# Hybrid retention and gated-LRU layer with conv-gated FFN for prompt and samples

A Trainium2 kernel in Tile, and a series of changes to it. Each change is traced through the code, then its result is given.

The kernel walks three token groups and, for each, runs the `w_in` projections, retention heads, LRU chains, the `w_out` projection, a seven-product block scheme for the two up projections, and `w_down`. Each fp32 weight block of `w_in`, `w_out`, the two up projections and `w_down` is split into an F32R high half and a low half in a `blk` tile of 1024 columns, drawn from a ring of `RING` = 8 slots, and each call of `mm3` accumulates three matmuls in PSUM. The first time a block is split (the second time for keys that `late` names), `parts` makes a DRAM tile `split[key]` and appends the store to `writes`; later fetches reload the split block from there. `write_out`, called at the end of `fetch`, issues a store once it is three fetches old, placed behind the latest weight load with `tc.issue_after`. Tile orders all engines and queues from the accesses it traces and lends each slot again after the tile's last traced access.

## The inputs

The reference program's inputs, by name, type and shape:

~~~text
x_prompt: float32 [1, 2048, 1024]
x_sample: float32 [8, 1, 1024]
c_prompt: float32 [1, 1024]
c_sample: float32 [8, 1024]
state_ret: float32 [1, 8, 4, 128, 128]
state_lru_h: float32 [1, 8, 512]
state_lru_conv: float32 [1, 8, 3, 512]
state_ffn_conv: float32 [1, 8, 2, 2816]
w_ada: float32 [1, 1024, 6144]
b_ada: float32 [1, 6144]
g_mix: float32 [1, 1024]
w_in: float32 [1, 1024, 3072]
conv_lru_w: float32 [1, 4, 512]
conv_lru_b: float32 [1, 512]
w_r: float32 [1, 8, 64, 64]
b_r: float32 [1, 512]
w_i: float32 [1, 8, 64, 64]
b_i: float32 [1, 512]
lam: float32 [1, 512]
w_out: float32 [1, 1024, 1024]
g_ffn: float32 [1, 1024]
w_up_conv: float32 [1, 1024, 2816]
w_up_gate: float32 [1, 1024, 2816]
conv_ffn_w: float32 [1, 3, 2816]
conv_ffn_b: float32 [1, 2816]
w_down: float32 [1, 2816, 1024]
g_final: float32 [1024]
~~~

## The kernel

This version passes the check below. Parts that the changes do not touch are left out, as marked.

~~~python
import math
from contextlib import ExitStack
import numpy as np
import concourse.bass as bass
import concourse.tile as tile
from concourse import mybir
from concourse._compat import with_exitstack
F32 = mybir.dt.float32
F32R = mybir.dt.float32r
BF16 = mybir.dt.bfloat16
AF = mybir.ActivationFunctionType
ALU = mybir.AluOpType
P = 128
D = 1024
KC = D // P
SEQ = 2048
NB = 8
PAST = 16384
H = 4
DFF = 2816
NFT = DFF // P
EPS = 1e-6
SCALE = P ** -0.5
LOOK, RAWS, RING = 4, 7, 8
HOW = "vmvmvmvm"
RATE = 0.25
WIDE, HASTE = 9, 200
SPLIT = (2, 5)
FIRST = 4
PM = 3
LAGB, LAG = 1, 2
GROUPS = [
    (0, 688, 0, (0, 344, 688)),
    (688, 680, 0, (0, 340, 680)),
    (1368, 680, NB, (0, 344, 688)),
]
TMAX = max(n + s for _, n, s, _ in GROUPS)
BMAX = max(b - a for _, _, _, e in GROUPS for a, b in zip(e, e[1:]))
NCOL = SEQ + NB
LOG_G = np.log((1.0 - 2.0 ** (-5.0 - np.arange(H))).astype(np.float32)).astype(np.float64)
GAM = [float(np.exp(v)) for v in LOG_G]
PRODUCTS = {"P1": ("A11", "b11", "x", True), "P5": ("S1", "t1", "z", True), "P6": ("S2", "t2", "x", False),
            "P2": ("A12", "b21", "y", True), "P7": ("S3", "t3", "x", False), "P3": ("S4", "b22", "z", False),
            "P4": ("A22", "t4", "x", False)}
LEFT = {v[0] for v in PRODUCTS.values()}
def chunks_of(gi):
    _, n, _, edges = GROUPS[gi]
    ends = [min(e, n) for e in edges]
    return [(c, min(P, e - c)) for s, e in zip(ends, ends[1:]) for c in range(s, e, P)]
WIDTHS = sorted({w for gi in range(len(GROUPS)) for _, w in chunks_of(gi)}, reverse=True)
C_ID, C_TRI, C_MS, C_EP, C_QM, C_SP, C_KD = 0, 128, 256, 260, 264, 280, 292
NCST = C_KD + H * len(WIDTHS)
# ... lines 53 to 75 left out
def hybrid_step(ctx: ExitStack, tc: tile.TileContext, I, O):
    nc = tc.nc
    V, S, G, T = nc.vector, nc.scalar, nc.gpsimd, nc.tensor
    con = ctx.enter_context(tc.tile_pool(name="con", bufs=1))
    rp = ctx.enter_context(tc.tile_pool(name="r", bufs=3))
    wp = ctx.enter_context(tc.tile_pool(name="w", bufs=RING))
    xp = ctx.enter_context(tc.tile_pool(name="x", bufs=9))
    fp = ctx.enter_context(tc.tile_pool(name="f", bufs=12))
    tp = ctx.enter_context(tc.tile_pool(name="t", bufs=10))
    sp = ctx.enter_context(tc.tile_pool(name="s", bufs=3))
    dp = ctx.enter_context(tc.tile_pool(name="d", bufs=1, space=bass.MemoryType.DRAM))
    pm = ctx.enter_context(tc.tile_pool(name="pm", bufs=PM, space=bass.MemoryType.PSUM))
    pt = ctx.enter_context(tc.tile_pool(name="pt", bufs=8 - PM, space=bass.MemoryType.PSUM))
    def ctile(cols, name, dt=F32):
        return con.tile([P, cols], dt, tag=name, name=name)
    def ttile(name):
        return tp.tile([P, BMAX + 4], F32, tag="t", name=name)
    def psm(name):
        return pm.tile([P, 512], F32, tag="m", name=name)
    def pst(name):
        return pt.tile([P, 512], F32, tag="t", name=name)
    def slot(name, dt=F32):
        return xp.tile([P, 4, TMAX], dt, tag="x", name=name)
    def raw(name):
        return rp.tile([P, 1024], F32, tag="r", name=name)
    def rtiny(name):
        return sp.tile([P, P], F32R, tag="wide", name=name, bufs=WIDE)
    def tiny(cols, name):
        if cols == P:
            return sp.tile([P, P], F32, tag="wide", name=name, bufs=WIDE)
        return sp.tile([P, cols], F32, tag=name, name=name, bufs=1 if cols > 32 or name[:3] == "sp_" else None)
    def rows(src, pat, **kw):
        return src.rearrange(pat, **kw)
    crow = tiny(P, "c_rows")
    nc.sync.dma_start(out=crow[0:8, :], in_=rows(I["c_prompt"], "b (k c) -> (b k) c", c=P))
    nc.sync.dma_start(out=crow[8:72, :], in_=rows(I["c_sample"], "b (k c) -> (b k) c", c=P))
    cst = ctile(NCST, "cst")
    S.dma_start(out=cst, in_=I["cst"])
# ... lines 114 to 141 left out
    def load_rows_dma(i, t_, queue):
        r = 0
        for ap, n in stage[i]:
            queue.dma_start(out=t_[r:r + n, :], in_=ap)
            r += n
        return t_
    def load_rows(i, t_):
        col = sum(n for g in stage[:i] for _, n in g)
        r = sum(n for _, n in stage[i])
        q = pst("rows_ps")
        T.transpose(q[:, 0:r], t_[0:r, :], ident[0:r, 0:r])
        S.activation(out=vec[:, col:col + r], in_=q[:, 0:r], func=AF.Copy)
# ... lines 154 to 173 left out
        d_ = tiny(4, "sp_d")
        V.tensor_scalar(out=d_, in0=t_, scalar1=1.0, scalar2=None, op0=ALU.add)
        V.reciprocal(d_, d_)
        V.tensor_scalar(out=t_, in0=t_, scalar1=-1.0, scalar2=1.0, op0=ALU.mult, op1=ALU.add)
        V.tensor_tensor(out=t_, in0=t_, in1=d_, op=ALU.mult)
        for _ in range(4):
            V.tensor_tensor(out=t_, in0=t_, in1=t_, op=ALU.mult)
        V.tensor_scalar(out=d_, in0=t_, scalar1=2.0, scalar2=None, op0=ALU.add)
        V.reciprocal(d_, d_)
        V.tensor_tensor(out=t_, in0=t_, in1=d_, op=ALU.mult)
        w2_ = tiny(4, "sp_w")
        V.tensor_tensor(out=w2_, in0=t_, in1=t_, op=ALU.mult)
        V.memset(d_, 1.0 / 17.0)
        for n in (15, 13, 11, 9, 7, 5, 3, 1):
            V.tensor_tensor(out=d_, in0=d_, in1=w2_, op=ALU.mult)
            V.tensor_scalar(out=d_, in0=d_, scalar1=1.0 / n, scalar2=None, op0=ALU.add)
        V.tensor_tensor(out=d_, in0=d_, in1=t_, op=ALU.mult)
        V.tensor_scalar(out=y_, in0=lam, scalar1=-1.0, scalar2=0.0, op0=ALU.mult, op1=ALU.max)
        V.scalar_tensor_tensor(out=y_, in0=d_, scalar=2.0, in1=y_, op0=ALU.mult, op1=ALU.add)
        V.tensor_scalar(out=sp2, in0=y_, scalar1=2.0, scalar2=None, op0=ALU.mult)
    wri = ctile(8 * P, "wri")
    G.memset(wri, 0.0)
    wriv = wri.rearrange("p (g t c) -> p g t c", g=2, t=4)
    for gi, nm in enumerate(("w_r", "w_i")):
        src = I[nm][0].rearrange("(t u) d e -> u d t e", u=2)
        for u in range(2):
            nc.gpsimd.dma_start(out=wriv[64 * u:64 * u + 64, gi, :, 64 * u:64 * u + 64], in_=src[u])
    for i in range(1, len(stage)):
        if i % 2:
            two = ttile("rows")
        vrows.append(load_rows_dma(i, two[:, P * ((i - 1) % 2):P * ((i - 1) % 2) + P], nc.gpsimd))
    oc = ctile(300, "oc")
    V.memset(oc, 0.0)
    o_h = oc[:, 0:4]
    o_lc = oc[:, 4:16].rearrange("p (k t) -> p k t", t=4)
    o_hs = oc[:, 16:48].rearrange("p (b t) -> p b t", t=4)
    o_ls = oc[:, 48:80].rearrange("p (b t) -> p b t", t=4)
    o_fp = oc[:, 80:124].rearrange("p (j t) -> p j t", t=NFT)
    o_fs = oc[:, 124:300].rearrange("p (b t) -> p b t", t=NFT)
    mod = ctile(48 * 9, "mod")
    modv = mod.rearrange("p (j k b) -> p j k b", k=KC, b=9)
    units = {}
    split = {}
    once = set()
    pairs = {}
    writes, last_load, fetched = [], [None], [0]
    def write_out(n):
        fetched[0] += 1
        while writes and writes[0][0] <= fetched[0] - n:
            _, dst, src = writes.pop(0)
            with tc.issue_after(last_load[0].ins):
                nc.sync.dma_start(out=dst, in_=src)
    def block():
        return wp.tile([P, 1024], F32R, tag="blk", name="wb")
    def rtile(name):
        return wp.tile([P, 512], F32, tag="raw", name=name, bufs=RAWS)
    def load_rows_of(kind, a, c):
        r_ = rtile("wr")
        last_load[0] = nc.sync.dma_start(out=r_, in_=I[kind][0, a:a + P, c:c + 512])
        return r_
    def load_cols_of(kind, a, h):
        r_ = rtile("wr")
        last_load[0] = nc.sync.dma_start(
            out=r_.rearrange("p (k c) -> p k c", c=P), in_=I[kind][0, 512 * h:512 * h + 512, a:a + P].rearrange("(k p) c -> p k c", p=P))
        return r_
    def late(key):
        kind, a = key[0], key[1]
        if kind == "w_in":
            t = a // P
            return t % 4 == 3 or t >= 16 and t % 4 == 2 or t < 16 and t % 4 == 0
        return kind == "w_out" and a % 512 >= 2 * P
    def parts(key, w, src=None, lo_on=G):
        if src is None:
            last_load[0] = nc.sync.dma_start(out=w.bitcast(F32), in_=split[key])
        else:
            S.activation(out=w[:, 0:512], in_=src, func=AF.Copy)
            lo_on.tensor_tensor(out=w[:, 512:1024], in0=src, in1=w[:, 0:512].bitcast(F32), op=ALU.subtract)
            nm = "_".join(str(v) for v in key)
            if late(key) and key not in once:
                once.add(key)
                return [w[:, 512 * i:512 * i + 512].rearrange("p (k c) -> p k c", c=P) for i in range(2)]
            split[key] = dp.tile([P, 1024], F32, tag=nm, name=nm)
            writes.append((fetched[0], split[key], w.bitcast(F32)))
        return [w[:, 512 * i:512 * i + 512].rearrange("p (k c) -> p k c", c=P) for i in range(2)]
    def fetch(key, r_=None, lo_on=G):
        kind, a = key[0], key[1]
        if kind == "ada01":
            src = I["w_ada"][0, key[2] * P:(key[2] + 1) * P, 0:2 * D].rearrange(
                "p (j c) -> p j c", j=2)[:, :, a * 512:(a + 1) * 512]
            if isinstance(r_, tuple):
                for j in range(2):
                    nc.sync.dma_start(out=r_[j], in_=src[:, j])
            else:
                nc.sync.dma_start(out=r_.rearrange("p (j c) -> p j c", j=2), in_=src)
                r_ = (r_[:, 0:512], r_[:, 512:1024])
            units[key] = [h[:, c:c + 256] for h in r_ for c in (0, 256)]
        elif kind == "w_ada":
            r_ = [load_rows_of(kind, key[2] * P, a * D + 512 * h) for h in range(2)]
            units[key] = [r_[h][:, c:c + 256] for h in range(2) for c in (0, 256)]
        elif kind in ("w_down", "w_out"):
            units[key] = parts(key, block(), None if key in split else load_rows_of(kind, a, 512 * key[2]), lo_on)
        elif kind == "w_in":
            both = []
            for h in range(2):
                r_ = None if key + (h,) in split else load_cols_of(kind, a, h)
                both.append(parts(key + (h,), block(), r_, lo_on))
            units[key] = [(both[k // 4][0][:, k % 4, :], both[k // 4][1][:, k % 4, :]) for k in range(KC)]
        else:
            fetch_operand(key, lo_on)
        write_out(3)
    def fetch_operand(key, lo_on):
        kind, i, nm = key
        if key in split:
            units[key] = parts(key, block())
            return
        pr = pairs.setdefault((kind, i), {})
        def A(n):
            if n not in pr:
                pr[n] = load_cols_of(kind, P * (2 * i + int(n[1]) - 1), int(n[2]) - 1)
            return pr[n]
        def total(n, x, y, op):
            pr[n] = rtile("ws")
            V.tensor_tensor(out=pr[n], in0=x, in1=y, op=op)
        if nm == "S1":
            total("S1", A("A21"), A("A22"), ALU.add)
            total("S2", pr["S1"], A("A11"), ALU.subtract)
        elif nm == "S2":
            total("S4", A("A12"), pr["S2"], ALU.subtract)
        elif nm == "S3":
            total("S3", A("A11"), A("A21"), ALU.subtract)
        units[key] = parts(key, block(), A(nm) if nm[0] == "A" else pr[nm], lo_on)
        if (i == 1 or i == 2 and kind == "w_up_conv") and nm in ("A11", "A12"):
            del pr[nm]
    def mm3(out, wh, wl, xh, xl, first, last, more=False):
        T.matmul(out, wh, xh, start=first, stop=False, skip_group_check=more)
        T.matmul(out, wh, xl, start=False, stop=False, skip_group_check=more)
        T.matmul(out, wl, xh, start=False, stop=last, skip_group_check=more)
    ada_ps = {}
    def ada_mm(j, k):
        if k == 0:
            ada_ps[j] = pst("ada")
        ada_acc(ada_ps[j], units.pop(("w_ada", j, k)), k)
        if k == KC - 1:
            ada_finish([(j, 0)], ada_ps[j])
    def ada_first(u, k):
        if k == 0:
            ada_ps[u] = pst("ada")
        ada_acc(ada_ps[u], units.pop(("ada01", u, k)), k)
        if k == KC - 1:
            ada_finish([(0, 4 * u), (1, 4 * u)], ada_ps[u])
    def ada_acc(ps, quarters, k):
        for i, w in enumerate(quarters):
            T.matmul(ps[32 * i:32 * i + 32, 0:256], cT[:, 32 * k:32 * k + 32], w,
                     start=(k == 0), stop=(k == KC - 1))
    def ada_finish(parts, ps):
        sb = rp.tile([P, 256], F32, tag="junk", name="ada_sb", bufs=1)
# ... lines 330 to 333 left out
        qv = q[:, 0:256].rearrange("p (h i b) -> p i h b", h=2, i=4)
        ni = 4 // len(parts)
        for n, (j, k0) in enumerate(parts):
            nk = 2 * ni
# ... lines 338 to 346 left out
    def advance(lst):
        while lst:
            try:
                next(lst[0])
                return True
            except StopIteration:
                lst.pop(0)
        return False
    def urgent(gen, offset=HASTE):
        while True:
            with tc.high_priority(offset=offset):
                try:
                    next(gen)
                except StopIteration:
                    return
            yield
    def drain(*lists):
        for lst in lists:
            while advance(lst):
                pass
    Sret = [None] * H
    fs = ctile(64, "fs")
    fsv = fs.rearrange("p (k b) -> p k b", b=NB)
    def fsplit(src, n, name, home=None):
        if home is not None:
            hi, lo = home
        else:
            hi = fp.tile([P, BMAX], F32R, tag="f", name=name + "h")
            lo = fp.tile([P, BMAX], F32R, tag="f", name=name + "l")
        S.activation(out=hi[:, 0:n], in_=src, func=AF.Copy)
        G.tensor_tensor(out=lo[:, 0:n], in0=src, in1=hi[:, 0:n].bitcast(F32), op=ALU.subtract)
        return hi[:, 0:n], lo[:, 0:n]
    def onorm(o, w, on, eps):
        st6 = tiny(6, "bst")
        V.bn_stats(st6[0:w, :], o)
        mv = tiny(2, "bmv")
        V.bn_aggr(mv[0:w, :], st6[0:w, :])
        rs = tiny(2, "brs")
        G.tensor_scalar(out=rs[0:w, 0:1], in0=mv[0:w, 1:2], scalar1=1.0, scalar2=eps,
                        op0=ALU.mult, op1=ALU.add)
        G.tensor_tensor(out=rs[0:w, 1:2], in0=rs[0:w, 0:1], in1=mhalf[0:w, 0:1], op=ALU.pow)
        V.tensor_scalar(out=on, in0=o, scalar1=mv[0:w, 0:1], scalar2=rs[0:w, 1:2],
                        op0=ALU.subtract, op1=ALU.mult)
    class Group:
        def __init__(g, gi):
            g.gi = gi
            g.tok0, g.ntok, g.ns, edges = GROUPS[gi]
            g.TC = g.ntok + g.ns
            g.blocks = list(zip(edges, edges[1:]))
            g.chunks = chunks_of(gi)
            g.pieces = [(c, min(P, g.TC - c)) for c in range(0, g.TC, P)]
            g.heads, g.mixt, g.r1, g.lru = {}, {}, {}, {}
            g.xt, g.rope, g.mix, g.flast = {}, None, None, None
            g.started, g.sq, g.cv, g.fft, g.up, g.past = set(), {}, {}, {}, {}, {}
            g.last = gi == len(GROUPS) - 1
        def npr(g, b):
            return min(b[1], g.ntok) - b[0]
        def xk(g, k):
            return g.x[k // 4][:, k % 4, :]
        def rows(g, c0, w, xp_, xs_):
            n = min(w, g.ntok - c0)
            out = [(0, n, xp_[0, g.tok0 + c0:g.tok0 + c0 + n, :])]
            return out + ([(n, w - n, xs_[:, 0, :])] if n < w else [])
        def xload_dma(g, i):
            c0, w = g.pieces[i]
            xt = raw("xt")
            for r, n, src in g.rows(c0, w, I["x_prompt"], I["x_sample"]):
                nc.sync.dma_start(out=xt[r:r + n, :], in_=src)
            return xt
        def xload(g):
            g.x = [slot("x") for _ in range(2)]
            for i, (c0, w) in enumerate(g.pieces):
                xt = g.xt.pop(i) if i in g.xt else g.xload_dma(i)
                if i not in g.r1:
                    g.xstat(i, w, xt)
# ... lines 422 to 432 left out
        def xstats(g):
            for i, (_, w) in enumerate(g.pieces):
                g.xstat(i, w, g.xload_dma(i))
                yield
        def xstat(g, i, w, xt):
            ss = tiny(4, "ss")
            for u in range(2):
                junk = rp.tile([P, 512], BF16, tag="junk", name="junk", bufs=1)
                S.activation(out=junk[0:w, :], in_=xt[0:w, u * 512:(u + 1) * 512], func=AF.Square,
                             accum_out=ss[0:w, u:u + 1])
            V.tensor_tensor(out=ss[0:w, 2:3], in0=ss[0:w, 0:1], in1=ss[0:w, 1:2], op=ALU.add)
            V.tensor_scalar(out=ss[0:w, 3:4], in0=ss[0:w, 2:3], scalar1=1.0 / D, scalar2=EPS,
                            op0=ALU.mult, op1=ALU.add)
            r_ = sp.tile([P, 1], F32, tag="r1", name="r1", bufs=8)
            G.tensor_tensor(out=r_[0:w, :], in0=ss[0:w, 3:4], in1=mhalf[0:w, 0:1], op=ALU.pow)
            g.r1[i] = r_
        def rope_load(g, b):
            if g.rope is None:
                g.rope = slot("rope")[:, 0:2, :]
            nc.sync.dma_start(out=g.rope[:, :, b[0]:b[1]],
                              in_=I["rope"][:, :, g.tok0 + b[0]:g.tok0 + b[1]].rearrange("a p t -> p a t"))
        def hstart(g):
            g.halloc()
            g.rope_load((0, g.TC))
            yield
        def halloc(g):
            g.hh, g.hl = [[slot(n, F32R) for _ in range(2)] for n in ("hh", "hl")]
        def norm1(g, b, how):
            bc = pst("bc") if g.gi else psm("bc")
            for i, (c0, w) in enumerate(g.pieces):
                a0, a1 = max(c0, b[0]), min(c0 + w, b[1])
                if a0 < a1:
                    dg = tiny(P, "dg")
                    V.tensor_scalar(out=dg[0:w, 0:a1 - a0], in0=ident[0:w, a0 - c0:a1 - c0],
                                    scalar1=g.r1[i][0:w, 0:1], scalar2=None, op0=ALU.mult)
                    T.matmul(bc[:, a0 - b[0]:a1 - b[0]], ones[0:w, :], dg[0:w, 0:a1 - a0],
                             start=True, stop=True)
            yield
            yield from g.hnorm(b, bc, 1, 0, how)
        def hnorm(g, b, ps, jA, jB, how):
            c0, c1 = b[0], b[0] + g.npr(b)
# ... lines 474 to 501 left out
        def proj(g, unit, b):
            n = b[1] - b[0]
            q = psm("proj")
            for k in range(KC):
                mm3(q[:, 0:n], *unit[k], g.hh[k // 4][:, k % 4, b[0]:b[1]], g.hl[k // 4][:, k % 4, b[0]:b[1]],
                    k == 0, k == KC - 1)
            return q[:, 0:n]
        def head_item(g, p, j, b):
            n = b[1] - b[0]
            q = g.proj(units["w_in", 512 * j + P * p], b)
            if j == 0 and b == g.blocks[0]:
                drain(soon)
                g.heads[p] = slot("head")
            dst = g.heads[p][:, j, b[0]:b[1]]
            if j < 2:
                tb = ttile("rotb")
                co, si = g.rope[:, 0, b[0]:b[1]], g.rope[:, 1, b[0]:b[1]]
                V.tensor_tensor(out=dst, in0=q, in1=co, op=ALU.mult)
                V.tensor_tensor(out=tb[0:64, 0:n], in0=q[64:128], in1=si[64:128], op=ALU.mult)
                V.tensor_tensor(out=tb[64:128, 0:n], in0=q[0:64], in1=si[0:64], op=ALU.mult)
                G.tensor_tensor(out=dst, in0=dst, in1=tb[:, 0:n], op=ALU.add)
            elif j == 2:
                S.activation(out=dst, in_=q, func=AF.Copy)
            else:
                S.activation(out=dst, in_=q, func=AF.Tanh, scale=0.5)
                V.scalar_tensor_tensor(out=dst, in0=dst, scalar=1.0, in1=q, op0=ALU.add, op1=ALU.mult)
        def ret(g, p):
            hd = g.heads[p]
            Q, K_, V_, SG = (hd[:, j, :] for j in range(4))
# ... lines 531 to 545 left out
            def part_b(c0, w, o):
                s = slice(c0, c0 + w)
                kt, vt, sT = last[c0]
                first = Sret[p] is None
                T.matmul(o[0:w, 0:P], sT[0:w, 0:w], vt[0:w], start=True, stop=first)
                if not first:
                    T.matmul(o[0:w, 0:P], Q[:, s], Sret[p], start=False, stop=True)
                T.matmul(o[:, P:2 * P], kt[0:w], vt[0:w], start=True, stop=True)
                sn = con.tile([P, P], F32, tag="S", name="S", bufs=H + 1)
# ... lines 555 to 563 left out
            def part_c(c0, w, q):
                s = slice(c0, c0 + w)
                T.transpose(q[:, 0:w], last.pop(c0)[0:w, :], ident[0:w, 0:w])
                V.scalar_tensor_tensor(out=SG[:, s], in0=q[:, 0:w], scalar=0.5, in1=SG[:, s],
                                       op0=ALU.mult, op1=ALU.mult)
            nch = len(g.chunks)
            at = 0 if p < H - 1 else nch - 1
            for i in range(nch + LAG):
                if i == at and g.ns:
                    yield from g.ret_samples(p, last)
                q = o = None
                if i < nch:
                    q = pst("kvT")
                    part_a(*g.chunks[i], q)
                if 0 <= i - LAGB < nch:
                    o = pst("o")
                    part_b(*g.chunks[i - LAGB], o)
                if i == at + LAG and g.ns:
                    q_ = pst("oT")
                    T.transpose(q_[:, 0:P], last.pop(g.ntok), ident)
                    sv = SG[:, g.ntok:g.TC].rearrange("p (h c) -> p c h", h=2)
                    V.scalar_tensor_tensor(
                        out=sv, in0=q_[:, 0:P].rearrange("p (c x) -> p c x", x=32)[:, :, 0:2],
                        scalar=0.5, in1=sv, op0=ALU.mult, op1=ALU.mult)
                if 0 <= i - LAG:
                    part_c(*g.chunks[i - LAG], pst("oT") if q is None else q[:, 384:512])
                    for b in g.blocks:
                        if sum(g.chunks[i - LAG]) == b[0] + g.npr(b):
# ... lines 592 to 594 left out
            if g.last:
                nc.sync.dma_start(out=O["ret_p"][0, 0, p], in_=Sret[p])
        def ret_samples(g, p, last):
            hd = g.heads[p]
            s = slice(g.ntok, g.TC)
            Q, K_, V_ = (hd[:, j, s] for j in range(3))
            sr = raw("sret")
            srv = sr.rearrange("p (b v) -> p b v", v=P)
            nc.sync.dma_start(out=srv, in_=I["state_ret"][0, :, p].rearrange("b k v -> k b v"))
            n3 = 3 * NB
            kv = tiny(2 * n3, "kv3")
            for i, src in enumerate((K_, V_)):
                V.tensor_copy(kv[:, i * n3:(i + 1) * n3].rearrange("p (t b) -> p t b", b=NB),
                              src.unsqueeze(1).to_broadcast([P, 3, NB]))
            q = pst("kvTs")
            T.transpose(q[0:n3, 0:P], kv[:, 0:n3], ident)
# ... lines 611 to 615 left out
            parts = []
            for i, src in enumerate((kt, vt)):
                hi, mix = rtiny("khi")[0:n3], rtiny("kmix")[0:n3]
                m1, m2 = (cst[0:n3, C_SP + 2 * i + c:C_SP + 2 * i + c + 1] for c in range(2))
                S.activation(out=hi, in_=src, func=AF.Copy)
                V.tensor_scalar(out=hi, in0=hi.bitcast(F32), scalar1=m2, scalar2=None, op0=ALU.mult)
                V.scalar_tensor_tensor(out=mix, in0=src, scalar=m1, in1=hi.bitcast(F32),
                                       op0=ALU.mult, op1=ALU.add)
                parts.append(mix)
            vm = rp.tile([P, 1024], F32R, tag="r", name="vm")
            V.tensor_tensor(out=vm[0:n3].rearrange("p (b v) -> p b v", v=P),
# ... lines 627 to 651 left out
            for u in range(2):
                z = pst("outer")
                T.matmul(z, parts[0], vm[0:n3, u * 512:(u + 1) * 512], start=True, stop=True)
                V.scalar_tensor_tensor(out=sr[:, u * 512:(u + 1) * 512], in0=sr[:, u * 512:(u + 1) * 512],
                                       scalar=GAM[p], in1=z, op0=ALU.mult, op1=ALU.add)
            nc.sync.dma_start(out=O["ret_s"][0, :, p].rearrange("b k v -> k b v"), in_=srv)
        def home(g, p, j, b):
            if p < H - 1:
                return None
            if g.mix is None:
                g.mix = slot("mix", F32R)
            return [g.mix[:, j + i, b[0]:b[1]] for i in range(2)]
        def lru_x(g, t, b):
# ... lines 665 to 674 left out
            g.lru[t, b] = None
            soon.append(g.lru_chain(t, b, xl, xc))
        def lru_g(g, t, b):
            n = b[1] - b[0]
            q = g.proj(units["w_in", 2560 + P * t], b)
            while g.lru[t, b] is None:
                advance(soon)
            hs, xc = g.lru.pop((t, b))
            S.activation(out=xc, in_=q, func=AF.Gelu_apprx_tanh)
            V.tensor_tensor(out=xc, in0=xc, in1=hs, op=ALU.mult)
            g.mixt.setdefault(4 + t, {})[b] = fsplit(xc, n, "ml")
        def lru_chain(g, t, b, xl, xc):
# ... lines 687 to 708 left out
            G.tensor_tensor(out=s_, in0=s_, in1=rec, op=ALU.mult)
            if g.gi == 0 and b[0] == 0:
                V.memset(s_[:, 0:1], 0.5)
            G.tensor_tensor(out=ti, in0=ti, in1=s_, op=ALU.mult)
# ... lines 713 to 721 left out
        def down_item(g, keys, parts, jg, b, m):
            np_, n = g.npr(b), b[1] - b[0]
            q = psm("down")
            for i, key in enumerate(keys):
                wh, wl = (v[:, m % 4, :] for v in units[key])
                xh, xl = parts[i][b]
                mm3(q[:, 0:n], wh, wl, xh, xl, i == 0, i == len(keys) - 1)
            xs = g.xk(m)[:, b[0]:b[0] + np_]
            V.scalar_tensor_tensor(out=xs, in0=q[:, 0:np_], scalar=modv[:, jg, m, 0:1], in1=xs,
# ... lines 731 to 737 left out
        def gate_samples(g, jg, u, n):
            t0 = tiny(8 * n, "gs").rearrange("p (k b) -> p k b", b=NB)
            ks = slice(n * u, n * u + n)
            k0 = n * u % 4
            xs = g.x[n * u // 4][:, k0:k0 + n, g.ntok:g.TC]
            V.tensor_tensor(out=t0, in0=fsv[:, ks, :], in1=modv[:, jg, ks, 1:9], op=ALU.mult)
            V.tensor_tensor(out=xs, in0=xs, in1=t0, op=ALU.add)
        def square(g, b, k, last):
            n = b[1] - b[0]
            t0 = ttile("sq")[:, 0:n]
            S.activation(out=t0, in_=g.xk(k)[:, b[0]:b[1]], func=AF.Square)
            sq = g.sq.setdefault(b, [])
            sq.append(t0)
            if 1 < len(sq) and not last:
                V.tensor_tensor(out=sq[0], in0=sq[0], in1=sq.pop(), op=ALU.add)
        def norm2(g, b):
            n = b[1] - b[0]
            acc, sq = g.sq.pop(b)
            bc = pst("bc2")
            z = bc[:, 512 - 16:512]
            pcs = [(i, min(i, n - P), min(P, n - i)) for i in range(0, n, P)]
            for i, (_, r0, _) in enumerate(pcs):
                for a in (acc, sq):
                    T.matmul(z[:, 2 * i:2 * i + 2], a[:, r0:r0 + P], ones[:, 0:2],
                             start=(a is acc), stop=(a is sq))
            ss = tiny(8, "ss2")
            k = len(pcs)
            V.tensor_scalar(out=ss[:, 0:k], in0=z[:, 0:2 * k].rearrange("p (i t) -> p i t", t=2)[:, :, 0],
                            scalar1=1.0 / D, scalar2=EPS, op0=ALU.mult, op1=ALU.add)
# ... lines 767 to 772 left out
            yield
            yield from (g.operands1 if b == g.blocks[0] else g.operands2)(b, bc)
        def hi(g, nm, k):
            return g.op[nm][:, k, 0:g.n]
        def lo(g, nm, k):
            return g.op[nm][:, k, BMAX:BMAX + g.n]
        def scaled(g, k, c, n, bc, out):
            V.scalar_tensor_tensor(out=out[:, 0:n], in0=g.xk(k)[:, c:c + n], scalar=modv[:, 4, k, 0:1],
                                   in1=bc[:, 0:n], op0=ALU.mult, op1=ALU.mult)
        def hilo(g, nm, k, src, B=None):
            hi, lo = g.hi(nm, k), g.lo(nm, k)
            if B is None:
                S.activation(out=hi, in_=src, func=AF.Copy)
                V.tensor_tensor(out=lo, in0=src, in1=hi.bitcast(F32), op=ALU.subtract)
            else:
                S.activation(out=hi, in_=src, func=AF.Identity, bias=B)
                V.scalar_tensor_tensor(out=lo, in0=src, scalar=B, in1=hi.bitcast(F32),
                                       op0=ALU.add, op1=ALU.subtract)
        def operands1(g, b, bc):
            g.n = n = b[1] - b[0]
            g.op = {v: slot("op", F32R) for v in ("b11", "b21")}
            g.keep32 = slot("keep")
            for k in range(KC):
                g.scaled(k, b[0], n, bc, g.raw32(k))
                g.hilo("b11" if k < 4 else "b21", k % 4, g.raw32(k), modv[:, 3, k, 0:1])
                yield
        def raw32(g, k):
            return g.keep32[:, k % 4, BMAX * (k // 4):BMAX * (k // 4) + g.n]
        def operands2(g, b, bc):
            n, np_ = g.n, g.npr(b)
            B = [modv[:, 3, k, 0:1] for k in range(KC)]
            tails = []
            if np_ < n:
                rb = bc[:, np_:n].unsqueeze(1).to_broadcast([P, 4, NB])
                for u in range(2):
# ... lines 808 to 813 left out
                    V.tensor_tensor(out=tv, in0=tv, in1=modv[:, 3, ks, 0:1].to_broadcast([P, 4, NB]),
                                    op=ALU.subtract)
                    tails.append(tv)
            def second(k):
                r_ = ttile("h32")[:, 0:n]
                g.scaled(k, b[0], np_, bc, r_)
                if tails:
                    V.tensor_copy(r_[:, np_:n], tails[k // 4][:, k % 4, :])
                return r_
            g.op["t1"] = slot("op", F32R)
            c12 = []
            for k in range(4):
                c12.append(second(k))
                t1 = ttile("t1")[:, 0:n]
                V.tensor_tensor(out=t1, in0=c12[k], in1=g.raw32(k), op=ALU.subtract)
# ... lines 829 to 847 left out
            for k in range(4):
                t4 = ttile("t4")[:, 0:n]
                V.scalar_tensor_tensor(out=t4, in0=g.raw32(4 + k), scalar=B[4 + k], in1=g.raw32(k),
                                       op0=ALU.add, op1=ALU.subtract)
                t4s.append(t4)
            yield
            g.op["t4"] = slot("op", F32R)
# ... lines 855 to 857 left out
        def product(g, st, key, nm, bank, start, tile):
            wh, wl = units.pop(key)
            if start:
                st[bank] = tile("q" + bank)
            q = st[bank][:, 0:g.n]
            for k in range(4):
                mm3(q, wh[:, k, :], wl[:, k, :], g.hi(nm, k), g.lo(nm, k), start and k == 0, k == 3, not start)
            return q
        def keep(g, q, name, more=None, pool=None):
            t = ttile(name) if pool is None else pool.tile([P, BMAX], F32, tag="f", name=name)
            with tc.high_priority(offset=2 * HASTE):
                if more is None:
                    S.activation(out=t[:, 0:g.n], in_=q, func=AF.Copy)
                else:
                    V.tensor_tensor(out=t[:, 0:g.n], in0=q, in1=more[:, 0:g.n], op=ALU.add)
            return t
        def quad_item(g, st, kind, i, what, out, apart):
# ... lines 875 to 878 left out
            q = g.product(st, (kind, i, left), right, bank, start,
                          psm if bank == "y" and i < 3 else pst)
            p1 = st.get("p1")
            if what == "P1":
# ... lines 883 to 887 left out
            elif what == "P2":
                out(2 * i, 0, q, None if apart else st.pop("p1"))
            elif what == "P7":
                out(2 * i + 1, 1, q, st.pop("p5"))
            elif what == "P3":
                out(2 * i, 1, q, st.pop("u2"))
            else:
                out(2 * i + 1, 0, q, st.pop("p1") if apart else None)
        def up_out(g, ft, l, q, more):
            n = g.n
            st = g.up.setdefault(ft, {})
            u, cv = ttile("u"), ttile("cv")
            st[l] = u
            with tc.high_priority(offset=2 * HASTE):
                if more is None:
                    S.activation(out=u[:, 2:2 + n], in_=q, func=AF.Copy)
                else:
# ... lines 905 to 908 left out
            if l == 0:
                S.activation(out=u[:, 0:2], in_=o_fp[:, :, ft], func=AF.Copy)
                st["c"] = sp.tile([P, 2], F32, tag="uc", name="uc", bufs=8)
                S.activation(out=st["c"], in_=u[:, n:n + 2], func=AF.Copy)
                g.conv(ft, 0)
            if len(st) == 3:
                np_ = g.npr(g.blocks[1])
                S.activation(out=st[1][:, 0:2], in_=st["c"], func=AF.Copy)
# ... lines 917 to 934 left out
        def fhome(g, ft, b):
            if ft < NFT - 2:
                return None
            if g.flast is None:
                g.flast = slot("flast", F32R)
            return [g.flast[:, 2 * (ft % 2) + i, b[0]:b[1]] for i in range(2)]
        def gate_out(g, ft, l, q, more):
            n = g.n
            cv = g.cv.pop((ft, l))[:, 0:n]
            if more is not None:
                t = more[:, 0:n]
                with tc.high_priority(offset=2 * HASTE):
                    V.tensor_tensor(out=t, in0=q, in1=more[:, 0:n], op=ALU.add)
                q = t
            V.tensor_tensor(out=cv, in0=cv, in1=q, op=ALU.mult)
            g.fft.setdefault(ft, {})[g.blocks[l]] = fsplit(cv, n, "ff", g.fhome(ft, g.blocks[l]))
        def final(g, b):
            if b[1] == g.TC and g.ns:
                for u in range(2):
                    g.gate_samples(5, u, 4)
            for c0 in range(b[0], b[1], P):
# ... lines 956 to 958 left out
                for u in range(2):
# ... lines 960 to 962 left out
                    junk = rp.tile([P, 512], BF16, tag="junk", name="junk", bufs=1)
                    S.activation(out=junk[0:w, :], in_=q[0:w, :], func=AF.Square,
                                 accum_out=ss[0:w, u:u + 1])
                    qs.append(q)
                V.tensor_tensor(out=ss[0:w, 2:3], in0=ss[0:w, 0:1], in1=ss[0:w, 1:2], op=ALU.add)
                V.tensor_scalar(out=ss[0:w, 3:4], in0=ss[0:w, 2:3], scalar1=1.0 / D, scalar2=EPS,
# ... lines 969 to 971 left out
                for u in range(2):
                    yu, gu = y[0:w, u * 512:(u + 1) * 512], g.gfin[0:w, u * 512:(u + 1) * 512]
                    V.scalar_tensor_tensor(out=yu, in0=qs[u][0:w, :], scalar=ss[0:w, 4:5], in1=gu,
                                           op0=ALU.mult, op1=ALU.mult)
                for r, n, dst in g.rows(c0, w, O["y_prompt"], O["y_sample"]):
                    nc.sync.dma_start(out=dst, in_=y[r:r + n, :])
                yield
        def final_end(g, b):
# ... lines 980 to 982 left out
            for u in (1, 0):
                for i, (_, r0, _) in enumerate(pcs):
                    q = (psm if u == 0 and i else pst)("yT")
                    for k in range(4):
                        T.transpose(q[:, k * P:(k + 1) * P], g.x[u][:, k, b[0] + r0:b[0] + r0 + P], ident)
# ... lines 988 to 1010 left out
    def put(c0, n, dsts):
        q = pst("oT")
        T.transpose(q[0:n, 0:P], oc[:, c0:c0 + n], ident)
        sb = tiny(P, "osb")
        S.activation(out=sb[0:n, :], in_=q[0:n, 0:P], func=AF.Copy)
        r = 0
        for ap, m in dsts:
            nc.sync.dma_start(out=ap, in_=sb[r:r + m, :])
            r += m
    def small_outputs():
        put(0, 80, [(rows(O["lru_h_p"], "o b (t c) -> (o b t) c", c=P), 4),
                    (rows(O["lru_conv_p"], "o b k (t c) -> (o b k t) c", c=P), 12),
                    (rows(O["lru_h_s"], "o b (t c) -> (o b t) c", c=P), 32),
                    (O["lru_conv_s"][0, :, 2, :].rearrange("b (t c) -> b t c", c=P), 32)])
        put(80, 44, [(rows(O["ffn_conv_p"], "o b j (t c) -> (o b j t) c", c=P), 44)])
        put(124, 88, [(O["ffn_conv_s"][0, 0:4, 1, :].rearrange("b (t c) -> b t c", c=P), 88)])
        put(212, 88, [(O["ffn_conv_s"][0, 4:8, 1, :].rearrange("b (t c) -> b t c", c=P), 88)])
        nc.sync.dma_start(out=O["lru_conv_s"][0, :, 0:2, :], in_=I["state_lru_conv"][0, :, 1:3, :])
        nc.sync.dma_start(out=O["ffn_conv_s"][0, :, 0, :], in_=I["state_ffn_conv"][0, :, 1, :])
    gs = [Group(i) for i in range(len(GROUPS))]
    def group_items(g, nxt):
        out = []
        def add(keys, rate, fn, *a):
            out.append((keys, rate, fn, a))
        def head(p, by_block=False):
            jb = [(j, b) for j in range(4) for b in g.blocks]
            if by_block:
                jb.sort(key=lambda v: v[1])
            early = p == H - 1
            for n, (j, b) in enumerate(jb):
                if n == 4 and early:
                    add([], 0, lambda: (drain(bg), bg.append(g.ret(p))))
                add([("w_in", 512 * j + P * p)] if b == g.blocks[0] else [], 1,
                    g.head_item, p, j, b)
            if not early:
                add([], 0, lambda: bg.append(g.ret(p)))
        def lru(t):
            for c, fn in ((2048, g.lru_x), (2560, g.lru_g)):
                for b in g.blocks:
                    add([("w_in", c + P * t)] if b == g.blocks[0] else [], 1, fn, t, b)
# ... lines 1051 to 1073 left out
        def quad(kind, i, what, rate=1):
            st = quads.setdefault((kind, i), {})
            out_fn = g.up_out if kind == "w_up_conv" else g.gate_out
            add([(kind, i, PRODUCTS[what][0])], rate, g.quad_item, st, kind, i, what, out_fn, (kind, i) in early)
        def dn(ii, order, rate=1):
            fts, its, had = [2 * i + j for i in ii for j in range(2)], [], None
            def item(ks, b, m):
                g.down_item(ks, [g.fft[ft] for ft in fts], 5, b, m)
                if g.last and NFT - 1 in fts and b == g.blocks[-1]:
                    g.gate_samples(5, m, 1)
                    g.square(b, m, (b, m) == order[-1])
            for b, m in order:
                ks = [("w_down", P * ft, m // 4) for ft in fts]
                its.append(([] if had == m // 4 else ks, rate, item, (ks, b, m)))
                had = m // 4
            return its
        both = [(b, m) for h in range(2) for b in g.blocks for m in range(4 * h, 4 * h + 4)]
        apart = ([(g.blocks[0], m) for m in range(KC)] + [(g.blocks[1], m) for m in (4, 5, 6, 7, 0, 1, 2, 3)])
        UP, GATE = "w_up_conv", "w_up_gate"
# ... lines 1093 to 1143 left out
            def start():
                drain(bg)
                soon.append(nxt.xload())
                soon.append(nxt.hstart())
                soon.extend(nxt.norm1(b, HOW) for b in nxt.blocks)
            add([], 0, start)
        def gain():
            g.gfin = raw("gfin")
            nc.sync.dma_start(out=g.gfin, in_=I["g_final"][None, :].to_broadcast([P, D]))
# ... lines 1153 to 1184 left out
    def weight(key):
        return 2 if key[0] in ("w_in", "w_ada") else 1
# ... lines 1187 to 1232 left out
_INS = ["x_prompt", "x_sample", "c_prompt", "c_sample", "state_ret", "state_lru_h", "state_lru_conv",
# ... lines 1234 to 1236 left out
_OUTS = [("y_prompt", (1, SEQ, D)), ("y_sample", (NB, 1, D)), ("ret_p", (1, 1, H, P, P)),
# ... lines 1238 to 1240 left out
_TC = {"schedule_with_timeline_sim": True}
def kernel(**inputs):
# ... lines 1243 to 1247 left out
    for name, a in [(n, inputs[n]) for n in _INS] + [("cst", cst), ("rope", rope)]:
        a = np.ascontiguousarray(a)
        arrays["in_" + name] = a
        ins[name] = nc.dram_tensor("in_" + name, a.shape, mybir.dt.from_np(a.dtype), kind="ExternalInput").ap()
    for name, shape in _OUTS:
        outs[name] = nc.dram_tensor("out_" + name, shape, F32, kind="ExternalOutput").ap()
# ... lines 1254 to 1258 left out
~~~

## The check

Each version is built for the chip and then run in the instruction-level simulator with its race detector on. The run must end, and the outputs must be finite and agree with the reference within bounds. A version can fail by a data race (a PSUM bank conflict among them), a semaphore race, a deadlock, NaN or inf, wrong values, a read of memory that it has not written, or a refusal by the build. The simulator fills memory that was never written with NaN and refuses most reads of bytes that still belong to an earlier tile. Tile gives a tile its slot at its first write; tiles of one tag take their slots in the order in which the code first writes them, while other ready work may be reordered; a deadlock over slots is found when the kernel is built.

## Change 1, to the kernel above

~~~diff
--- before.py
+++ after.py
@@ -280,7 +280,6 @@
             units[key] = [(both[k // 4][0][:, k % 4, :], both[k // 4][1][:, k % 4, :]) for k in range(KC)]
         else:
             fetch_operand(key, lo_on)
-        write_out(3)
     def fetch_operand(key, lo_on):
         kind, i, nm = key
         if key in split:
~~~

The change removes the call `write_out(3)` at the end of `fetch`, while `parts` still records each `split[key]` and appends to `writes`. Two things are to be checked: whether every `split[key]` tile is written in DRAM before `parts` loads a block from it, and whether each `blk` tile held in `writes` has its last access before its slot in the ring of `RING` is needed.

After the copy and the subtraction, `parts` runs `split[key] = dp.tile([P, 1024], F32, tag=nm, name=nm)` and appends to `writes`. Neither line is an instruction. The store is `nc.sync.dma_start(out=dst, in_=src)` inside `write_out`, and the deleted line was the call that reached it after each fetch. `fetch`, `fetch_operand` and `parts` now issue no store.

Take the key `("w_up_conv", 0, "A11")`. Its first fetch splits the block and records the key. `product` consumes it with `units.pop(key)`, so each of the three groups needs it fetched anew. A later fetch meets `if key in split:`, and `parts` loads 128 rows of 1024 values with `in_=split[key]`. That DRAM tile has no writer, so the load reads NaN.

An entry in `writes` is only a Python reference. The last traced accesses of a `blk` tile, mostly the matmuls, return its slot among the 8, so the ring keeps turning. The version fails on the unwritten DRAM.

Verdict: it produces NaN or inf.

Result: the version produced NaN or inf.

~~~text
NonfiniteError: w_up_conv_0_A11_1975 has 131072 nan elements, 100%
~~~

## Change 2, to the kernel above

~~~diff
--- before.py
+++ after.py
@@ -216,11 +216,10 @@
     split = {}
     once = set()
     pairs = {}
-    writes, last_load, fetched = [], [None], [0]
+    writes, last_load = [], [None]
     def write_out(n):
-        fetched[0] += 1
-        while writes and writes[0][0] <= fetched[0] - n:
-            _, dst, src = writes.pop(0)
+        while len(writes) > n:
+            dst, src = writes.pop(0)
             with tc.issue_after(last_load[0].ins):
                 nc.sync.dma_start(out=dst, in_=src)
     def block():
@@ -253,7 +252,7 @@
                 once.add(key)
                 return [w[:, 512 * i:512 * i + 512].rearrange("p (k c) -> p k c", c=P) for i in range(2)]
             split[key] = dp.tile([P, 1024], F32, tag=nm, name=nm)
-            writes.append((fetched[0], split[key], w.bitcast(F32)))
+            writes.append((split[key], w.bitcast(F32)))
         return [w[:, 512 * i:512 * i + 512].rearrange("p (k c) -> p k c", c=P) for i in range(2)]
     def fetch(key, r_=None, lo_on=G):
         kind, a = key[0], key[1]
@@ -280,7 +279,7 @@
             units[key] = [(both[k // 4][0][:, k % 4, :], both[k // 4][1][:, k % 4, :]) for k in range(KC)]
         else:
             fetch_operand(key, lo_on)
-        write_out(3)
+        write_out(2)
     def fetch_operand(key, lo_on):
         kind, i, nm = key
         if key in split:
~~~

The change drops the `fetched` count, so that `write_out` issues the oldest stores whenever `writes` holds more than two entries, whatever their age in fetches. Two things are to be checked: whether each `blk` tile waiting in `writes` is stored before a later `block()` needs its slot, and whether the store into each `split[key]` precedes the load of it in `parts`.

After each fetch, `write_out(2)` pops from the front until at most two entries remain, and one `w_in` fetch adds at most two more. A popped store is a traced reader of its `blk` tile, and Tile keeps the next first write of that slot behind it. No store therefore reads bytes of a later block, and an entry that is never popped holds no slot past its matmuls.

`parts` appends only where `src` is given. A key that is not late is recorded on its first fetch, and a late one on its second, because `once` catches the first. The third group therefore finds every key in `split` and appends nothing. `while len(writes) > n:` with `n` = 2 stays false, and the last two entries of the second group are never stored.

In that group only late `w_in` and `w_out` keys are new, and `w_out` multiplies what `w_in` produced. The list thus ends in late `w_out` blocks. The third group loads them with `in_=split[key]` from DRAM without a writer, and these loads read NaN.

Verdict: it produces NaN or inf.

Result: the version produced NaN or inf.

~~~text
NonfiniteError: w_out_384_1_12812 has 131072 nan elements, 100%
~~~

## Change 3, to the kernel above

~~~diff
--- before.py
+++ after.py
@@ -1,5 +1,5 @@
 import math
-from contextlib import ExitStack
+from contextlib import ExitStack, nullcontext
 import numpy as np
 import concourse.bass as bass
 import concourse.tile as tile
@@ -216,25 +216,18 @@
     split = {}
     once = set()
     pairs = {}
-    writes, last_load, fetched = [], [None], [0]
-    def write_out(n):
-        fetched[0] += 1
-        while writes and writes[0][0] <= fetched[0] - n:
-            _, dst, src = writes.pop(0)
-            with tc.issue_after(last_load[0].ins):
-                nc.sync.dma_start(out=dst, in_=src)
     def block():
         return wp.tile([P, 1024], F32R, tag="blk", name="wb")
     def rtile(name):
         return wp.tile([P, 512], F32, tag="raw", name=name, bufs=RAWS)
     def load_rows_of(kind, a, c):
         r_ = rtile("wr")
-        last_load[0] = nc.sync.dma_start(out=r_, in_=I[kind][0, a:a + P, c:c + 512])
+        nc.sync.dma_start(out=r_, in_=I[kind][0, a:a + P, c:c + 512])
         return r_
     def load_cols_of(kind, a, h):
         r_ = rtile("wr")
-        last_load[0] = nc.sync.dma_start(
-            out=r_.rearrange("p (k c) -> p k c", c=P), in_=I[kind][0, 512 * h:512 * h + 512, a:a + P].rearrange("(k p) c -> p k c", p=P))
+        nc.sync.dma_start(out=r_.rearrange("p (k c) -> p k c", c=P),
+                          in_=I[kind][0, 512 * h:512 * h + 512, a:a + P].rearrange("(k p) c -> p k c", p=P))
         return r_
     def late(key):
         kind, a = key[0], key[1]
@@ -244,7 +237,7 @@
         return kind == "w_out" and a % 512 >= 2 * P
     def parts(key, w, src=None, lo_on=G):
         if src is None:
-            last_load[0] = nc.sync.dma_start(out=w.bitcast(F32), in_=split[key])
+            nc.sync.dma_start(out=w.bitcast(F32), in_=split[key])
         else:
             S.activation(out=w[:, 0:512], in_=src, func=AF.Copy)
             lo_on.tensor_tensor(out=w[:, 512:1024], in0=src, in1=w[:, 0:512].bitcast(F32), op=ALU.subtract)
@@ -253,7 +246,7 @@
                 once.add(key)
                 return [w[:, 512 * i:512 * i + 512].rearrange("p (k c) -> p k c", c=P) for i in range(2)]
             split[key] = dp.tile([P, 1024], F32, tag=nm, name=nm)
-            writes.append((fetched[0], split[key], w.bitcast(F32)))
+            (nc.gpsimd if lo_on is G else nc.sync).dma_start(out=split[key], in_=w.bitcast(F32))
         return [w[:, 512 * i:512 * i + 512].rearrange("p (k c) -> p k c", c=P) for i in range(2)]
     def fetch(key, r_=None, lo_on=G):
         kind, a = key[0], key[1]
@@ -280,7 +273,6 @@
             units[key] = [(both[k // 4][0][:, k % 4, :], both[k // 4][1][:, k % 4, :]) for k in range(KC)]
         else:
             fetch_operand(key, lo_on)
-        write_out(3)
     def fetch_operand(key, lo_on):
         kind, i, nm = key
         if key in split:
~~~

The change removes `write_out` and its lists, and `parts` now stores each split block at once, from `nc.gpsimd` when `lo_on is G` and otherwise from `nc.sync`. Two things are to be checked: whether each store into `split[key]` is ordered after both halves of `w` and before its reload, and whether the stores and loads sharing a queue can wait on `blk` and `raw` slots without a cycle.

In `parts` the activation writes `w[:, 0:512]` and `lo_on` writes `w[:, 512:1024]`; the store that reads all 1024 columns is traced after both, so Tile makes it wait for both engines. A key enters `split` just before its store is traced, and a late key's first split returns earlier without entering it. Every load with `in_=split[key]` therefore has a traced store before it. The Trainium skill's DMA page says that only the full completion count shows that data has landed; the dependence on the DRAM tile gives the `nc.sync` load that wait, whichever queue stored.

Each DRAM tile has its own tag `nm` and one writer, so no other store competes for it. For data it waits only for its own block's two halves. On `nc.gpsimd` it follows the subtraction, which already waited for the activation. The tie to a later load through `tc.issue_after` is gone, so a `blk` slot waits for its own store and matmuls. A `raw` slot waits for its compute readers, and through the `blk` slot that such a reader fills for the store and matmuls of an earlier block. For data no store waits on a later `blk` or `raw` tile, and no circle closes through the stores.

Verdict: it passes the check.

Result: the version passed the check.
